# A change to a kernel

A Trainium2 kernel in Tile for eight cores. Each change is traced through the code before it is run; then its result is given, and at the end why.

## The inputs

From the reference program:

~~~python
D_MODEL = 1024
BATCH = 1
SEQ = 1024
DEPTH = 1
CHUNK = 64
MIX_W = D_MODEL
FOX_W = MIX_W // 2
LRU_W = MIX_W - FOX_W
FOX_HEADS = 8
FOX_HD = FOX_W // FOX_HEADS
LRU_BLOCKS = 8
LRU_BW = LRU_W // LRU_BLOCKS
LRU_C = 8.0
CONV_K = 4
D_FF = 4 * D_MODEL
Q_BLOCK = 128
LN_EPS = 1e-5
DN_ALPHA = (2.0 * DEPTH) ** 0.25
DN_BETA = (8.0 * DEPTH) ** -0.25
Q_OFF = 0
K_OFF = Q_OFF + FOX_W
V_OFF = K_OFF + FOX_W
LX_OFF = V_OFF + FOX_W
LG_OFF = LX_OFF + LRU_W
FG_OFF = LG_OFF + LRU_W
IN_COLS = FG_OFF + FOX_HEADS
kernel_name = "fox_rglru_macaron_deepnorm_block"
_drawn_inputs = setup_float32
def setup_float32(seed: int = 0) -> dict:
    key = jax.random.key(0)
    ks = iter(jax.random.split(key, 32))
    f32 = jnp.float32
    def nrm(shape, scale):
        return jax.random.normal(next(ks), shape, f32) * scale
    d_in, d_ff = D_MODEL ** -0.5, D_FF ** -0.5
    x = jax.random.normal(next(ks), (BATCH, SEQ, D_MODEL), f32)
    w_in = nrm((DEPTH, D_MODEL, IN_COLS), d_in)
    w_in = w_in.at[:, :, V_OFF:V_OFF + FOX_W].multiply(DN_BETA)
    a0 = jax.random.uniform(next(ks), (DEPTH, LRU_W), f32, 0.9, 0.999)
    p = a0 ** (1.0 / LRU_C)
    lru_lambda = jnp.log(p) - jnp.log1p(-p)
    return {
        "x": x,
        "ffn1_w_gate": nrm((DEPTH, D_MODEL, D_FF), d_in),
        "ffn1_w_up": nrm((DEPTH, D_MODEL, D_FF), d_in),
        "ffn1_w_down": nrm((DEPTH, D_FF, D_MODEL), d_ff * DN_BETA),
        "ln1_g": 1.0 + nrm((DEPTH, D_MODEL), 0.02),
        "ln1_b": nrm((DEPTH, D_MODEL), 0.02),
        "w_in": w_in,
        "b_forget": 3.0 + nrm((DEPTH, FOX_HEADS), 0.1),
        "conv_w": nrm((DEPTH, CONV_K, LRU_W), CONV_K ** -0.5),
        "conv_b": nrm((DEPTH, LRU_W), 0.02),
        "rg_wa": nrm((DEPTH, LRU_BLOCKS, LRU_BW, LRU_BW), LRU_BW ** -0.5),
        "rg_ba": nrm((DEPTH, LRU_BLOCKS, LRU_BW), 0.02),
        "rg_wx": nrm((DEPTH, LRU_BLOCKS, LRU_BW, LRU_BW), LRU_BW ** -0.5),
        "rg_bx": nrm((DEPTH, LRU_BLOCKS, LRU_BW), 0.02),
        "lru_lambda": lru_lambda,
        "w_out": nrm((DEPTH, MIX_W, D_MODEL), (MIX_W ** -0.5) * DN_BETA),
        "ln2_g": 1.0 + nrm((DEPTH, D_MODEL), 0.02),
        "ln2_b": nrm((DEPTH, D_MODEL), 0.02),
        "ffn2_w_gate": nrm((DEPTH, D_MODEL, D_FF), d_in),
        "ffn2_w_up": nrm((DEPTH, D_MODEL, D_FF), d_in),
        "ffn2_w_down": nrm((DEPTH, D_FF, D_MODEL), d_ff * DN_BETA),
        "ln3_g": 1.0 + nrm((DEPTH, D_MODEL), 0.02),
        "ln3_b": nrm((DEPTH, D_MODEL), 0.02),
    }
def setup_float32(seed=0):
    import zlib
    import numpy as np
    out = dict(_drawn_inputs(seed))
    spreads = {}
    factors = {'ln1_g': 2.671,
     'b_forget': 64.0,
     'rg_ba': 30.05,
     'rg_bx': 28.697,
     'ln2_g': 2.831,
     'ln2_b': 2.847,
     'ln3_g': 7.538,
     'ln3_b': 7.769}
    for name, (base, spread) in spreads.items():
        noise = np.random.default_rng([zlib.crc32(name.encode()), seed]).standard_normal(out[name].shape)
        drawn = base * np.exp(spread * noise) if base else spread * noise
        out[name] = __import__('jax').numpy.asarray(drawn.astype(out[name].dtype))
    for name, factor in factors.items():
        out[name] = (out[name] * factor).astype(out[name].dtype)
    return out
def setup_inputs():
    return {k: jnp.asarray(v).astype(jnp.bfloat16) for k, v in setup_float32(0).items()}
~~~

## The kernel

This version passes the check below.

~~~python
from concourse import mybir, bass, libnrt
import concourse.tile as tile
from concourse.kernels.custom_comms.operand import DstId, remote_transfer
BF = mybir.dt.bfloat16
F32 = mybir.dt.float32
AF = mybir.ActivationFunctionType
ALU = mybir.AluOpType
AX = mybir.AxisListType
POOL = mybir.EngineType.Pool
SYNC = mybir.DependencyInfo(mybir.DependencyClass.Sync, mybir.DependencyReason.DATA)
ALPHA = 2.0 ** 0.25
EPS = 1e-5
NEG = -1e30
SLOT = 322
class Estimate:
    TABLES = {AF.Tanh: 0, AF.Exp: 0, AF.Softplus: 1, AF.Sqrt: 2}
    SLOTS = {"f": 3, "y": 2, "m": 3}
    def __init__(self):
        self.free = {"pe": 9.0, "dve": 9.0, "act": 9.0, "pool": 9.0}
        self.done = {}
        self.used = {}
        self.avail = {}
        self.rings = {k: [] for k in self.SLOTS}
        self.table = 0
    def ready(self, name, eng):
        t, by = self.done.get(name, (0.0, eng))
        return t + (0.2 if by != eng else 0.0 if eng == "pe" else 0.12)
    def issue(self, eng, cost, write, reads, early=0.0):
        t = max([self.free[eng] + early, self.avail.get(write, 0.0)] + [self.ready(r, eng) for r in reads])
        t += cost
        self.free[eng] = t
        self.done[write] = (max(t, self.done.get(write, (0.0,))[0]), eng)
        for n in reads + [write]:
            self.used[n] = max(t, self.used.get(n, 0.0))
    def slot(self, tag):
        ring = self.rings[tag]
        return self.used.get(ring[-self.SLOTS[tag]], 0.0) if len(ring) >= self.SLOTS[tag] else 0.0
    def psum(self, pool, tag, *args, **kw):
        t = pool.tile(*args, tag=tag, **kw)
        self.avail[t[:].tensor.name] = self.slot(tag) + 0.2
        self.rings[tag].append(t[:].tensor.name)
        return t
    def send(self, src, busy, flight):
        t = max(self.free["pool"], self.ready(src.tensor.name, "pool")) + busy
        self.free["pool"] = t
        return t + flight
class Watched:
    def __init__(self, engine, name, est):
        self.engine, self.name, self.est = engine, name, est
    def __getattr__(self, op):
        call = getattr(self.engine, op)
        def issue(*args, **kw):
            result = call(*args, **kw)
            aps = [a for a in args if hasattr(a, "tensor")]
            out = kw["out"] if "out" in kw else aps.pop(0)
            aps += [v for k, v in kw.items() if k != "out" and hasattr(v, "tensor")]
            n = max([out.free_size()] + [a.free_size() for a in aps])
            early = 0.0
            if self.name == "pe":
                cost = 0.0005 * n + 0.002
            elif self.name == "act":
                cost = 0.05 + 0.00084 * n + (0.08 if len(aps) > 1 else 0)
                table = self.est.TABLES.get(kw.get("func"))
                if table is not None and table != self.est.table:
                    self.est.table, early = table, 1.28
            elif self.name == "pool":
                cost = 0.5 if kw.get("op") == ALU.pow else 0.05 + n * (0.0021 if op == "tensor_tensor" else 0.001)
            else:
                fast = all(a.dtype == BF for a in [out] + aps) and op in ("tensor_copy", "tensor_tensor")
                cost = 0.07 + n * (0.0022 if op == "tensor_tensor_scan" else 0.00053 if fast else 0.00104)
            self.est.issue(self.name, cost, out.tensor.name, [a.tensor.name for a in aps], early)
            return result
        return issue
def input_shard_spec():
    head = ("hbm", "core_a", "core_b")
    return {
        "ffn1_w_gate": (None, None, "hbm"),
        "ffn1_w_up": (None, None, "hbm"),
        "ffn1_w_down": (None, "hbm", None),
        "ffn2_w_gate": (None, None, "hbm"),
        "ffn2_w_up": (None, None, "hbm"),
        "ffn2_w_down": (None, "hbm", None),
        "b_forget": (None, "hbm"),
        "conv_w": (None, None, head),
        "conv_b": (None, head),
        "rg_wa": (None, head, None, None),
        "rg_ba": (None, head, None),
        "rg_wx": (None, head, None, None),
        "rg_bx": (None, head, None),
        "lru_lambda": (None, head),
    }
def core_of(arm, rank):
    dst = arm.logical - arm.logical % 8 + rank
    ph = libnrt.logical_to_physical_core_id(dst, node_id_4=arm.node_id_4, trn_type="TRN2")
    pa = libnrt.PhysicalAddress.from_phys(ph, node_id=arm.node_id_4)
    return pa, libnrt.get_dma_mask_from_physical(int(arm) % 128, ph)
def engines_from(arm, rank):
    src = arm.logical - arm.logical % 8 + rank
    ph = libnrt.logical_to_physical_core_id(src, node_id_4=arm.node_id_4, trn_type="TRN2")
    return bin(libnrt.get_dma_mask_from_physical(ph, int(arm) % 128)).count("1")
def pair_send(tc, cc, sem, dst, src):
    for arm in tc.SwitchCoreId([POOL], n=128):
        pa, mask = core_of(arm, (arm.logical % 8) ^ 1)
        cc.remote_dma(dst, src, remote_sem=sem, pid=pa.pnc, routing_id=pa.rid, dma_engine_mask=mask)
    cc.wait_inc(sem, 16, acquire=[dst])
def group_send(tc, cc, sem, *pairs):
    for arm in tc.SwitchCoreId([POOL], n=128):
        me = arm.logical % 8
        a, h = me >> 1, me & 1
        dests = []
        for b in range(4):
            pa, mask = core_of(arm, 2 * b + h)
            dests.append((bin(mask).count("1"), b, pa, mask))
        dests.sort(key=lambda t: (t[0], t[1]))
        used, lanes = 0, []
        for _, b, pa, mask in dests:
            take = 0
            for e in range(16):
                if mask >> e & 1 and not used >> e & 1 and bin(take).count("1") < 4:
                    take |= 1 << e
            assert bin(take).count("1") == 4
            used |= take
            lanes.append((b, pa, take))
        for dst, src in pairs:
            cc.remote_dma_fused(
                [
                    remote_transfer(
                        dst_ids=[DstId(rid=pa.rid, pnc=pa.pnc)],
                        dma_engine_mask=take,
                        remote_sem=sem.sem,
                        src=src[:, b, :],
                        dst=dst[:, a, :],
                    )
                    for b, pa, take in lanes
                ]
            )
    cc.wait_inc(sem, 16 * len(pairs), acquire=[dst for dst, _ in pairs])
def kernel(tc, ins, outs):
    nc = tc.nc
    est = Estimate()
    V, S, G, T = (Watched(e, n, est) for e, n in
                  ((nc.vector, "dve"), (nc.scalar, "act"), (nc.gpsimd, "pool"), (nc.tensor, "pe")))
    def when(*tiles):
        return max(est.ready(t[:].tensor.name, "") for t in tiles)
    clock = [0.0]
    def soon():
        return clock[0] + 0.2
    with (
        tc.sbuf_pool(name="const", bufs=1) as cp,
        tc.sbuf_pool(name="wts", bufs=12) as wp,
        tc.sbuf_pool(name="keep", bufs=1) as kp,
        tc.sbuf_pool(name="tmp", bufs=1) as tp,
        tc.psum_pool(name="pf", bufs=3) as pf,
        tc.psum_pool(name="py", bufs=2) as py,
        tc.psum_pool(name="pm", bufs=3) as pm,
    ):
        queue = []
        def load(out, in_, paced=True):
            ins = nc.sync.dma_start(out=out, in_=in_)
            if paced and len(queue) > 2:
                tc.add_manual_dep(ins.ins, queue[-3].ins.name, SYNC, reason="few loads ahead of an exchange")
            queue.append(ins)
        def load_gate_up(n):
            gu = []
            for c in range(4):
                pair = []
                for nm in ("gate", "up"):
                    d = ins[f"ffn{n}_w_{nm}"][0].rearrange("(k p) c -> p k c", p=128)
                    pair.append((wp.tile([128, 8, 512], BF, name=f"w{nm}{n}{c}", tag="w"), d))
                for lo in (0, 256):
                    for t, d in pair:
                        for k in (0, 4) if n == 2 else (0,):
                            e = k + 4 if n == 2 else 8
                            load(t[:, k:e, lo : lo + 256], d[:, k:e, c * 512 + lo : c * 512 + lo + 256], n == 2)
                        if n == 1 and not pids:
                            pids.append(nc.sync.partition_id())
                            load_x(0)
                if n == 1 and c == 0:
                    load_x(1)
                gu.append([t for t, _ in pair])
            return gu
        def load_down(n):
            d = ins[f"ffn{n}_w_down"][0].rearrange("(k p) c -> p k c", p=128)
            dn = []
            for col in range(2):
                for kh in range(2):
                    t = wp.tile([128, 8, 512], BF, name=f"wd{n}{col}{kh}", tag="w")
                    step = 2 if n == 2 else 4
                    for lo in range(0, 8, step):
                        load(t[:, lo : lo + step, :],
                             d[:, 8 * kh + lo : 8 * kh + lo + step, col * 512 : (col + 1) * 512], n == 2 or col > 0)
                    dn.append(t)
            return dn
        xs, pids = [], []
        def load_x(half):
            xr = kp.tile([128, 1024], BF, name=f"x{half}", tag=f"x{half}")
            load(xr[:], ins["x"][0][bass.ds((pids[0] // 2) * 128 + 512 * half, 128), :], False)
            xs.append(xr)
        loading = tc.manual_schedule(engines={mybir.EngineType.SP})
        loading.__enter__()
        w1 = (load_gate_up(1), load_down(1))
        wi = [cp.tile([128, 8, 2, 256], BF, name=f"wi{p}", tag=f"wi{p}") for p in range(2)]
        wv = cp.tile([128, 8, 260], BF, name="wv")
        w_in = ins["w_in"][0].rearrange("(k p) c -> p k c", p=128)
        hs = pids[0] % 2
        for k in (0, 4):
            load(wv[:, k : k + 4, 0:256], w_in[:, k : k + 4, bass.ds(hs * 256 + 1024, 256)])
        load(wv[:, :, 256:260], w_in[:, :, bass.ds(hs * 4 + 2560, 4)])
        for j, off in ((2, 1536), (3, 2048), (0, 0), (1, 512)):
            for k in (0, 4):
                load(wi[j // 2][:, k : k + 4, j % 2, :], w_in[:, k : k + 4, bass.ds(hs * 256 + off, 256)])
        lnrow = {}
        def norm_rows(i):
            for c in "gb":
                nm = f"ln{i}_{c}"
                lnrow[nm] = cp.tile([128, 1024], BF, name=f"row_{nm}", tag=f"row{c}")
                load(lnrow[nm][:], ins[nm][0:1, :].to_broadcast([128, 1024]))
        wo = cp.tile([128, 4, 1024], BF, name="wo")
        w_out = ins["w_out"][0]
        for lo, off in ((0, 0), (64, 512)):
            for c in (0, 512):
                load(wo[lo : lo + 64, :, c : c + 512],
                     w_out[bass.ds(hs * 256 + off, 256), c : c + 512].rearrange("(s p) c -> p s c", p=64))
        w2 = (load_gate_up(2), load_down(2))
        norm_rows(3)
        fin = []
        for i in range(2):
            fin.append(cp.tile([128, 4, 1024], BF, name=f"fin{i}", tag=f"wi{i}"))
            for b in range(4):
                load(fin[i][:, b, :], ins["x"][0][128 * b : 128 * b + 128, :])
        loading.__exit__(None, None, None)
        warm = cp.tile([128, 128], BF, name="warm")
        V.memset(warm[:], 0.0)
        ident = cp.tile([128, 128], BF, name="ident")
        nident = cp.tile([128, 128], BF, name="nident")
        maskq = cp.tile([128, 128], BF, name="maskq")
        maskk = cp.tile([128, 128], BF, name="maskk")
        tri = cp.tile([128, 128], F32, name="tri")
        last = cp.tile([128, 128], F32, name="last")
        hident = cp.tile([128, 128], BF, name="hident")
        for t, val in ((ident, 1.0), (nident, -1.0), (hident, 0.5)):
            V.memset(t[:], val)
            G.affine_select(out=t[:], in_=t[:], pattern=[[-1, 128]], compare_op=ALU.is_equal,
                            fill=0.0, base=0, channel_multiplier=1)
        V.memset(maskq[:], 0.0)
        G.affine_select(out=maskq[:], in_=maskq[:], pattern=[[-1, 128]], compare_op=ALU.is_ge,
                        fill=NEG, base=0, channel_multiplier=1)
        V.memset(maskk[:], 0.0)
        G.affine_select(out=maskk[:], in_=maskk[:], pattern=[[1, 128]], compare_op=ALU.is_ge,
                        fill=NEG, base=0, channel_multiplier=-1)
        V.memset(tri[:], -1.0)
        G.affine_select(out=tri[:], in_=tri[:], pattern=[[1, 128]], compare_op=ALU.is_ge,
                        fill=0.0, base=0, channel_multiplier=-1)
        V.memset(last[:], 1.0)
        G.affine_select(out=last[:], in_=last[:], pattern=[[0, 128]], compare_op=ALU.is_ge,
                        fill=0.0, base=-127, channel_multiplier=1)
        vec = cp.tile([40, 128], BF, name="vec")
        V.memset(vec[:], 0.0)
        for i, nm in enumerate(("ln1_g", "ln1_b", "ln2_g", "ln2_b")):
            nc.gpsimd.dma_start(out=vec[8 * i : 8 * i + 8, :], in_=ins[nm][0].rearrange("(k p) -> k p", p=128))
        for lo in (0, 64):
            nc.gpsimd.dma_start(out=vec[32:36, lo : lo + 64], in_=ins["conv_w"][0])
            nc.gpsimd.dma_start(out=vec[36:37, lo : lo + 64], in_=ins["conv_b"][:, :])
            nc.gpsimd.dma_start(out=vec[38:39, lo : lo + 64], in_=ins["lru_lambda"][:, :])
        nc.gpsimd.dma_start(out=vec[37:38, 0:64], in_=ins["rg_ba"][0])
        nc.gpsimd.dma_start(out=vec[37:38, 64:128], in_=ins["rg_bx"][0])
        wax = cp.tile([128, 128], BF, name="wax")
        nc.gpsimd.dma_start(out=wax[64:128, 0:64], in_=ins["rg_wa"][0, 0])
        nc.gpsimd.dma_start(out=wax[64:128, 64:128], in_=ins["rg_wx"][0, 0])
        bfor = cp.tile([128, 4], BF, name="bfor")
        nc.gpsimd.dma_start(out=bfor[:], in_=ins["b_forget"][0:1, :].to_broadcast([128, 4]))
        vecT = cp.tile([128, 40], F32, name="vecT")
        taps = cp.tile([128, 4, 64], BF, name="taps")
        hbias = cp.tile([128, 1], F32, name="hbias")
        csp = cp.tile([128, 2], F32, name="csp")
        lng = {1: vecT[:, 0:8], 2: vecT[:, 16:24]}
        lnb = {1: vecT[:, 8:16], 2: vecT[:, 24:32]}
        def vectors():
            vps = est.psum(pm, "m", [128, 40], BF, name="vps")
            T.transpose(vps[:, :], vec[:, :], ident[0:40, 0:40])
            V.tensor_copy(vecT[:], vps[:, :])
            V.tensor_scalar(out=hbias[:], in0=vecT[:, 37:38], scalar1=0.5, scalar2=0.0, op0=ALU.mult, op1=ALU.add)
            S.activation(out=csp[:, 0:1], in_=vecT[:, 38:39], func=AF.Softplus, scale=-1.0)
            table(AF.Tanh)
            for i, m in ((1, -8.0), (0, -4.0)):
                V.tensor_scalar(out=csp[:, i : i + 1], in0=csp[:, 0:1], scalar1=m, scalar2=0.0,
                                op0=ALU.mult, op1=ALU.add)
            for i in range(4):
                V.tensor_scalar(out=taps[64:128, i, :], in0=ident[64:128, 64:128],
                                scalar1=vecT[64:128, 32 + i : 33 + i], scalar2=0.0, op0=ALU.mult, op1=ALU.add)
        def two(shape, dt, name):
            return [kp.tile(shape, dt, name=f"{name}{i}") for i in range(2)]
        rf1 = two([128, 1024], BF, "rf1")
        rwo = [rf1[0], kp.tile([128, 1024], BF, name="rwo")]
        rf2 = rf1
        rz = two([128, 4, SLOT], BF, "rz")
        rc = two([128, 4, 2], BF, "rc")
        rm = two([128, 4, 128], BF, "rm")
        ka = kp.tile([128, 1024], BF, name="ka")
        qa = two([128, 512], BF, "qa")
        V.memset(ka[64:128, :], 0.0)
        V.memset(ka[96:97, :], 1.0)
        for t in qa:
            V.memset(t[64:128, :], 0.0)
            V.memset(t[64:67, :], 1.0)
        lxp = kp.tile([128, 3 + 1024], BF, name="lxp")
        V.memset(lxp[64:128, 0:3], 0.0)
        carry = two([128, 5], F32, "carry")
        V.memset(carry[0][:, 0:1], 0.0)
        hcarry = two([128, 1], F32, "hcarry")
        V.memset(hcarry[0][64:128, :], 0.0)
        halves = cp.tile([128, 1], F32, name="halves")
        V.memset(halves[:], -0.5)
        spare = cp.tile([1, 2], F32, name="spare")
        V.memset(spare[:], 0.25)
        ones4 = cp.tile([128, 4], F32, name="ones4")
        V.memset(ones4[:], 1.0)
        def to_columns(src, dst, g=None, b=None):
            p = [est.psum(pm, "m", [128, 4, 128], BF, name="tps") for _ in range(2)]
            for k in range(8):
                T.transpose(p[k // 4][:, k % 4, :], src[:, k * 128 : (k + 1) * 128], ident[:])
            if g is None:
                V.tensor_copy(dst[:, 0:4, :], p[0][:])
                S.copy(dst[:, 4:8, :], p[1][:])
            else:
                for k in range(4):
                    V.tensor_scalar(out=dst[:, k, :], in0=p[0][:, k, :], scalar1=g[:, k : k + 1],
                                    scalar2=b[:, k : k + 1], op0=ALU.mult, op1=ALU.add)
                    S.activation(out=dst[:, k + 4, :], in_=p[1][:, k, :], func=AF.Identity,
                                 scale=g[:, k + 4 : k + 5], bias=b[:, k + 4 : k + 5])
        def table(func):
            S.activation(out=spare[:, 1:2], in_=spare[:, 0:1], func=func)
        def gate_up(w, xT, hT, landed):
            def evacuate(i, ps):
                th = tp.tile([128, 256], F32, name="th", tag="th", bufs=2)
                S.activation(out=th[:], in_=ps[:, 0, :], func=AF.Tanh, scale=0.5)
                V.scalar_tensor_tensor(out=th[:], in0=th[:], scalar=1.0, in1=ps[:, 0, :],
                                       op0=ALU.add, op1=ALU.mult)
                V.scalar_tensor_tensor(out=hT[:, i * 256 : (i + 1) * 256], in0=th[:], scalar=0.25 / ALPHA,
                                       in1=ps[:, 1, :], op0=ALU.mult, op1=ALU.mult)
            waiting = []
            for i in range(8):
                c, bp = divmod(i, 2)
                while held and len(waiting) > 2:
                    yield soon()
                while len(waiting) > 2:
                    evacuate(*waiting.pop(0))
                if i > 2 and est.slot("f") > clock[0]:
                    yield est.slot("f")
                ps = est.psum(pf, "f", [128, 2, 256], F32, name="ps")
                for j in range(2):
                    for b in range(2):
                        blk = 2 * bp + b
                        for k in range(8):
                            T.matmul(ps[:, j, b * 128 : (b + 1) * 128],
                                     w[0][c][j][:, k, blk * 128 : (blk + 1) * 128], xT[:, k, :],
                                     start=k == 0, stop=k == 7)
                        if j == 0 and b == 0:
                            while waiting and not held:
                                evacuate(*waiting.pop(0))
                        yield landed(2 * i + j + b)
                waiting.append((i, ps))
            while held:
                yield soon()
            for one in waiting:
                evacuate(*one)
        def residual(y, xT, col):
            for k in range(4):
                T.matmul(y[:, k * 128 : (k + 1) * 128], xT[:, 4 * col + k, :], hident[:], start=k == 0, stop=False)
        def down(w, xT, hT, landed, spare_bank, col, out):
            pool, tag = (pf, "f") if spare_bank else (py, "y")
            y = est.psum(pool, tag, [128, 512], F32, name="y")
            residual(y, xT, col)
            for kb in range(16):
                T.matmul(y[:], hT[:, kb * 128 : (kb + 1) * 128], w[1][2 * col + kb // 8][:, kb % 8, :],
                         start=False, stop=kb == 15)
                if kb % 2 and kb < 15:
                    yield landed(16 + 4 * col + kb // 4 + 1)
            out.append(y)
        def reduce_pair(half, name, start, column, recv, out):
            late = name == "out" and half == 0
            while holder and not late:
                yield soon()
            if not late:
                holder.append(recv)
                cc, sems = start()
            snd = tp.tile([128, 1024], BF, name="snd", tag="snd", bufs=2)
            st = tp.tile([128, 2, 6], F32, name="st", tag="st", bufs=2)
            s = tp.tile([128, 1024], F32, name="s", tag="s", bufs=2)
            ys, landing = [], []
            for n in range(2):
                yield from column(n, ys)
                r = slice(n * 512, (n + 1) * 512)
                if n and name != "out":
                    held.append(1)
                yield when(ys[n])
                S.copy(snd[:, r], ys[n][:])
                yield when(snd)
                if not late:
                    pair_send(tc, cc, sems[n], recv[:, r], snd[:, r])
                    landing.append(est.send(snd[:], 0.9, 1.0))
            if late:
                while "ffn2" not in marks[1]:
                    yield soon()
                cc, sems = start()
                for n in range(2):
                    r = slice(n * 512, (n + 1) * 512)
                    pair_send(tc, cc, sems[n], recv[:, r], snd[:, r])
                    landing.append(est.send(snd[:], 0.9, 1.0))
            marks[half].add(name + " sent")
            for n in range(2):
                yield landing[n]
                r = slice(n * 512, (n + 1) * 512)
                V.tensor_tensor(out=s[:, r], in0=ys[n][:], in1=recv[:, r], op=ALU.add)
                V.bn_stats(out=st[:, n, :], in_=s[:, r])
            if not late:
                holder.clear()
            mv = tp.tile([128, 2], F32, name="mv", tag="mv", bufs=2)
            V.bn_aggr(out=mv[:], in_=st[:])
            rs = tp.tile([128, 4], F32, name="rs", tag="rs", bufs=2)
            V.tensor_scalar(out=rs[:, 2:3], in0=mv[:, 1:2], scalar1=EPS / ALPHA**2, scalar2=0.0,
                            op0=ALU.add, op1=ALU.add)
            G.tensor_tensor(out=rs[:, 0:1], in0=rs[:, 2:3], in1=halves[:, 0:1], op=ALU.pow)
            V.tensor_scalar(out=rs[:, 3:4], in0=mv[:, 0:1], scalar1=-1.0, scalar2=0.0, op0=ALU.mult, op1=ALU.add)
            G.tensor_tensor(out=rs[:, 1:2], in0=rs[:, 3:4], in1=rs[:, 0:1], op=ALU.mult)
            yield when(rs)
            if name == "out":
                V.scalar_tensor_tensor(out=s[:, 0:512], in0=s[:, 0:512], scalar=mv[:, 0:1],
                                       in1=lnrow["ln3_g"][:, 0:512], op0=ALU.subtract, op1=ALU.mult)
                out.extend((s, mv, rs))
                yield 0
                return
            xn = tp.tile([128, 1024], BF, name="xn", tag="xn", bufs=2)
            V.tensor_scalar(out=xn[:, 0:640], in0=s[:, 0:640], scalar1=mv[:, 0:1], scalar2=rs[:, 0:1],
                            op0=ALU.subtract, op1=ALU.mult)
            S.activation(out=xn[:, 640:1024], in_=s[:, 640:1024], func=AF.Identity, scale=rs[:, 0:1], bias=rs[:, 1:2])
            out.append(xn)
            marks[half].add(name + " rows")
            yield when(xn)
        def layer_norm_mid(i, xn, half, out):
            xT = kp.tile([128, 8, 128], BF, name=f"xT{i}{half}", tag=f"xT{half}")
            to_columns(xn, xT, lng[i], lnb[i])
            out.append(xT)
            held.clear()
            yield when(xT)
        def mix_in(cc, half, sems, xT, out):
            zs = kp.tile([128, 4, SLOT], BF, name=f"zs{half}", tag="zs")
            cs_ = tp.tile([128, 4, 2], BF, name="cs_", tag="cs_", bufs=2)
            G.memset(zs[:, :, 320:322], 1.0)
            vf = est.psum(pm, "m", [128, 260], F32, name="vf")
            for k in range(8):
                T.matmul(vf[:], xT[:, k, :], wv[:, k, :], start=k == 0, stop=k == 7)
            f = tp.tile([128, 12], F32, name="f", tag="f", bufs=2)
            V.tensor_tensor(out=f[:, 0:4], in0=vf[:, 256:260], in1=bfor[:], op=ALU.add)
            S.activation(out=f[:, 8:12], in_=f[:, 0:4], func=AF.Softplus, scale=-1.0)
            table(AF.Tanh)
            V.tensor_copy(zs[:, :, 256:320], vf[:, 0:256].rearrange("p (s c) -> p s c", s=4))
            marks[half].add("gates")
            yield 0
            r = rz[half]
            for part in (1, 0):
                zp = []
                for w in range(2):
                    z = est.psum(*((pm, "m") if half == 0 else (pf, "f")), [128, 2, 128], F32, name="zp")
                    for j in range(2):
                        for k in range(8):
                            T.matmul(z[:, j, :], wi[part][:, k, w, j * 128 : (j + 1) * 128],
                                     xT[:, k, :], start=k == 0, stop=k == 7)
                    zp.append(z)
                    if w == 0:
                        yield 0
                        if part == 0:
                            group_send(tc, cc, sems[0], (r[64:128, :, 0:256], zs[64:128, :, 0:256]), (rc[half][:], cs_[:]))
                            t1 = est.send(zs[:], 1.0, 1.2)
                            spawn(half, t1)
                    if part and w == 0:
                        cs = est.psum(pm, "m", [128, 4], F32, name="cs")
                        T.matmul(cs[:], tri[:], f[:, 8:12], start=True, stop=True)
                        V.tensor_copy(cs_[:].bitcast(F32), cs[:].unsqueeze(2))
                yield when(zp[1])
                lo = 64 * part
                for odd in range(2):
                    dst = zs[lo : lo + 64, odd:4:2, :]
                    if part == 0:
                        S.mul(dst[:, :, 0:128], zp[0][64 * odd : 64 * odd + 64], 0.125)
                    else:
                        S.copy(dst[:, :, 0:128], zp[0][64 * odd : 64 * odd + 64])
                    V.tensor_copy(dst[:, :, 128:256], zp[1][64 * odd : 64 * odd + 64])
                yield 0 if part else when(zs)
            group_send(tc, cc, sems[1], (r[0:64, :, 0:256], zs[0:64, :, 0:256]), (r[:, :, 256:322], zs[:, :, 256:322]))
            marks[half].add("z sent")
            out.append(est.send(zs[:], 1.0, 1.6))
            yield t1
        def forget_sums(half):
            c = rc[half][:].bitcast(F32)
            own = tp.tile([128, 4, 1], F32, name="c", tag="c", bufs=2)
            V.tensor_copy(own[:], c)
            tot = est.psum(pm, "m", [128, 4], F32, name="tot")
            T.matmul(tot[:], last[:], own[:, :, 0], start=True, stop=True)
            V.tensor_tensor_scan(out=carry[half][:, 1:5], data0=ones4[:], data1=tot[:], initial=carry[half][:, 0:1],
                                 op0=ALU.mult, op1=ALU.add)
            if half == 0:
                V.tensor_copy(carry[1][:, 0:1], carry[0][:, 4:5])
            neg = tp.tile([128, 4], F32, name="neg", tag="neg", bufs=2)
            V.scalar_tensor_tensor(out=neg[:], in0=carry[half][:, 0:4], scalar=-1.0, in1=own[:, :, 0],
                                   op0=ALU.mult, op1=ALU.subtract)
            t3 = tp.tile([128, 4, 3], BF, name="t3", tag="t3", bufs=2)
            V.tensor_copy(t3[:, :, 0], neg[:])
            V.tensor_tensor(out=neg[:], in0=neg[:], in1=t3[:, :, 0], op=ALU.subtract)
            V.tensor_copy(t3[:, :, 1], neg[:])
            V.tensor_tensor(out=t3[:, :, 2], in0=neg[:], in1=t3[:, :, 1], op=ALU.subtract)
            yield when(t3)
            rows = est.psum(pm, "m", [128, 512], F32, name="rows")
            for b in range(4):
                T.matmul(rows[64:67, b * 128 : (b + 1) * 128], t3[:, b, :], ident[:], start=True, stop=True)
            V.tensor_copy(ka[64:67, half * 512 : half * 512 + 512], rows[64:67, :])
        def lru(half, mix):
            r = rz[half]
            t0 = half * 512
            P = slice(64, 128)
            def t(name, dt=F32):
                return tp.tile([128, 512], dt, name=name, tag=name)
            V.tensor_copy(lxp[P, 3 + t0 : 3 + t0 + 512].rearrange("p (s c) -> p s c", s=4), r[P, :, 0:128])
            lg = r[P, :, 128:256]
            g = t("g")
            g4 = g[P, :].rearrange("p (s c) -> p s c", s=4)
            yield when(lxp)
            cu = est.psum(pf, "f", [128, 512], F32, name="cu")
            for j in range(4):
                T.matmul(cu[P, :], taps[P, j, :], lxp[P, t0 + j : t0 + j + 512], start=j == 0, stop=j == 3)
            u = t("u", BF)
            S.activation(out=u[P, :], in_=cu[P, :], func=AF.Identity, bias=vecT[P, 36:37])
            yield when(u)
            S.activation(out=g4, in_=lg, func=AF.Square)
            G.tensor_scalar(out=g[P, :], in0=g[P, :], scalar1=0.044715, scalar2=1.0, op0=ALU.mult, op1=ALU.add)
            G.tensor_tensor(out=g4, in0=g4, in1=lg, op=ALU.mult)
            gp = est.psum(pf, "f", [128, 512], F32, name="gp")
            T.matmul(gp[:], wax[P, :], u[P, :], start=True, stop=True)
            th = t("gth")
            S.activation(out=th[:], in_=gp[:], func=AF.Tanh, scale=0.5, bias=hbias[:])
            a = t("a")
            b = t("b")
            S.activation(out=b[P, :], in_=th[0:64, :], func=AF.Exp, scale=csp[0:64, 1:2], bias=csp[0:64, 1:2])
            yield when(th)
            V.tensor_scalar(out=b[P, :], in0=b[P, :], scalar1=-1.0, scalar2=-1.0, op0=ALU.mult, op1=ALU.max)
            S.activation(out=a[P, :], in_=th[0:64, :], func=AF.Exp, scale=csp[0:64, 0:1], bias=csp[0:64, 0:1])
            yield when(b)
            S.activation(out=g[P, :], in_=g[P, :], func=AF.Tanh, scale=0.7978845608028654)
            G.tensor_scalar(out=g[P, :], in0=g[P, :], scalar1=1.0, scalar2=0.5, op0=ALU.add, op1=ALU.mult)
            G.tensor_tensor(out=g4, in0=g4, in1=lg, op=ALU.mult)
            yield when(b)
            S.activation(out=b[P, :], in_=b[P, :], func=AF.Sqrt, bias=1.0)
            table(AF.Exp)
            V.scalar_tensor_tensor(out=th[P, :], in0=th[P, :], scalar=1.0, in1=u[P, :],
                                   op0=ALU.add, op1=ALU.mult)
            yield when(b, th)
            V.scalar_tensor_tensor(out=b[P, :], in0=b[P, :], scalar=0.5, in1=th[P, :], op0=ALU.mult, op1=ALU.mult)
            V.tensor_tensor_scan(out=b[P, :], data0=a[P, :], data1=b[P, :], initial=hcarry[half][P, 0:1],
                                 op0=ALU.mult, op1=ALU.add)
            if half == 0:
                V.tensor_copy(hcarry[1][P, :], b[P, 511:512])
            V.scalar_tensor_tensor(out=mix[P, :, :], in0=g4, scalar=1.0 / ALPHA,
                                   in1=b[P, :].rearrange("p (s c) -> p s c", s=4), op0=ALU.mult, op1=ALU.mult)
            marks[half].add("lru")
        def attention(half, mix, landing):
            r, q = rz[half], qa[half]
            k0 = half * 512
            yield from forget_sums(half)
            yield landing
            V.tensor_copy(q[0:64, :].rearrange("p (s c) -> p s c", s=4), r[0:64, :, 0:128])
            V.tensor_copy(ka[0:64, k0 : k0 + 512].rearrange("p (s c) -> p s c", s=4), r[0:64, :, 128:256])
            yield when(q, ka)
            mx = tp.tile([128, 8], F32, name="mx", tag="mx", bufs=2)
            mb = tp.tile([128, 4], BF, name="mb", tag="mb", bufs=2)
            for i in range(4):
                for ch in range(half + 1):
                    sp = est.psum(pm, "m", [128, 512], F32, name="sp")
                    n = 512 if ch < half else i * 128
                    lhs = q[0:67, i * 128 : (i + 1) * 128]
                    if n:
                        T.matmul(sp[:, 0:n], lhs, ka[0:67, ch * 512 : ch * 512 + n], start=True, stop=True)
                    if ch == half:
                        d = slice(n, n + 128)
                        T.matmul(sp[:, d], lhs, ka[0:67, k0 + n : k0 + n + 128], start=True, stop=False)
                        T.matmul(sp[:, d], ident[:], maskq[:], start=False, stop=True)
                        n += 128
                    V.reduce_max(out=mx[:, 2 * i + ch : 2 * i + ch + 1], in_=sp[:, 0:n], axis=AX.X)
                if half:
                    V.tensor_tensor(out=mx[:, 2 * i : 2 * i + 1], in0=mx[:, 2 * i : 2 * i + 1],
                                    in1=mx[:, 2 * i + 1 : 2 * i + 2], op=ALU.max)
                if i < 3:
                    yield est.slot("m")
            V.tensor_copy(mb[:], mx[:, 0:8:2])
            yield when(mb)
            mr = est.psum(pm, "m", [128, 512], F32, name="mr")
            for i in range(4):
                T.matmul(mr[96:97, i * 128 : (i + 1) * 128], mb[:, i : i + 1], nident[:], start=True, stop=True)
            S.copy(q[96:97, :], mr[96:97, :])
            yield when(q)
            pts = []
            for j in range(4 * half + 4):
                jj = j - 4 * half
                q0 = max(0, jj) * 128
                sp = est.psum(pm, "m", [128, 512], F32, name="sp")
                lhs = ka[0:97, j * 128 : (j + 1) * 128]
                if jj >= 0:
                    T.matmul(sp[:, q0 : q0 + 128], lhs, q[0:97, q0 : q0 + 128], start=True, stop=False)
                    T.matmul(sp[:, q0 : q0 + 128], ident[:], maskk[:], start=False, stop=True)
                    if q0 + 128 < 512:
                        T.matmul(sp[:, q0 + 128 : 512], lhs, q[0:97, q0 + 128 : 512], start=True, stop=True)
                else:
                    T.matmul(sp[:, :], lhs, q[0:97, :], start=True, stop=True)
                pt = tp.tile([128, 512], BF, name="pt", tag="pt", bufs=8)
                S.activation(out=pt[:, q0:512], in_=sp[:, q0:512], func=AF.Exp)
                pts.append(pt)
                yield est.slot("m") if j < 4 * half + 3 else when(pt)
            o = est.psum(pm, "m", [128, 4, 65], F32, name="o")
            for i in range(4):
                n = 4 * half + i + 1
                for j in range(n):
                    T.matmul(o[:, i, :], pts[j][:, i * 128 : (i + 1) * 128],
                             rz[j // 4][:, j % 4, 256:321], start=j == 0, stop=j == n - 1)
            rcp = tp.tile([128, 4], F32, name="rcp", tag="rcp", bufs=2)
            V.reciprocal(out=rcp[:], in_=o[:, :, 64])
            on = tp.tile([128, 4, 64], BF, name="on", tag="on", bufs=2)
            V.scalar_tensor_tensor(out=on[:], in0=o[:, :, 0:64], scalar=1.0 / ALPHA,
                                   in1=rcp[:].unsqueeze(2).to_broadcast([128, 4, 64]), op0=ALU.mult, op1=ALU.mult)
            yield when(on)
            ot = est.psum(pm, "m", [64, 4, 128], BF, name="ot")
            for i in range(4):
                T.transpose(ot[:, i, :], on[:, i, :], ident[:])
            V.tensor_copy(mix[0:64, :, :], ot[:])
        def mix_out(half, xT, landing, n, out):
            y = est.psum(py, "y", [128, 512], F32, name="yo")
            residual(y, xT, n)
            yield landing
            for s in range(4):
                T.matmul(y[:], rm[half][:, s, :], wo[:, s, n * 512 : (n + 1) * 512], start=False, stop=s == 3)
            out.append(y)
        def finish(cc, sems, half, s, mv, rs):
            ob = kp.tile([128, 1024], BF, name=f"ob{half}", tag=f"x{half}")
            xn = tp.tile([128, 1024], BF, name="xn", tag="xn", bufs=2)
            g, b = lnrow["ln3_g"], lnrow["ln3_b"]
            c0, c1 = slice(0, 512), slice(512, 1024)
            S.activation(out=xn[:, c1], in_=s[:, c1], func=AF.Identity, scale=rs[:, 0:1], bias=rs[:, 1:2])
            V.scalar_tensor_tensor(out=ob[:, c0], in0=s[:, c0], scalar=rs[:, 0:1], in1=b[:, c0],
                                   op0=ALU.mult, op1=ALU.add)
            for c, sem in ((c0, sems[0]), (c1, sems[1])):
                if c is c1:
                    V.tensor_tensor(out=ob[:, c], in0=xn[:, c], in1=g[:, c], op=ALU.mult)
                    V.tensor_tensor(out=ob[:, c], in0=ob[:, c], in1=b[:, c], op=ALU.add)
                for arm in tc.SwitchCoreId([POOL], n=128):
                    me = arm.logical % 8
                    a, hh = me >> 1, me & 1
                    rows = slice(64 * hh, 64 * hh + 64)
                    pa, mask = core_of(arm, 0)
                    cc.remote_dma(fin[half][rows, a, c], ob[rows, c], remote_sem=sem,
                                  pid=pa.pnc, routing_id=pa.rid, dma_engine_mask=mask)
                    if me == 0:
                        cc.wait_inc(sem, sum(engines_from(arm, k) for k in range(8)), acquire=[fin[half][:, :, c]])
            sent = G.memset(spare[:, 0:1], 0.25)
            for c in (c0, c1):
                store = nc.sync.dma_start(
                    out=outs[0][0][512 * half : 512 * half + 512, c].rearrange("(a p) d -> p a d", p=128),
                    in_=fin[half][:, :, c],
                )
                tc.add_manual_dep(store.ins, sent.ins.name, SYNC, reason="sends first")
        holder = []
        held = []
        mixs = [kp.tile([128, 4, 128], BF, name=f"mixs{i}", tag="mixs") for i in range(2)]
        stack = []
        def exchange(sems, bufs):
            if stack:
                stack.pop().__exit__(None, None, None)
            block = tc.collective(replica_groups=[list(range(8))], shared_outs=[t[:] for t in bufs], sems=sems)
            cc = block.__enter__()
            stack.append(block)
            return cc
        cc1 = exchange(7, (rf1[0], rf1[1], rc[0], rz[0], rm[0]))
        later = {}
        def second():
            if "2" not in later:
                later["2"] = exchange(7, (rwo[0], rc[1], rz[1], rm[1], rwo[1]))
            return later["2"]
        def third():
            if "3" not in later:
                later["3"] = exchange(8, (rf2[0], rf2[1], fin[0], fin[1]))
            return later["3"]
        def landed1(i):
            return 15.2 + 1.6 * i - 1.0
        def landed2(i):
            return 66 + 1.85 * i
        marks = [set(), set()]
        def ffn(n, half, xT, out):
            w, landed = ((w1, landed1), (w2, landed2))[n - 1]
            spare_bank = n == 2 and half == 0
            hT = tp.tile([128, 2048], BF, name=f"hT{n}{half}", tag="hT", bufs=2)
            yield from gate_up(w, xT, hT, landed)
            out.append(lambda col, l: down(w, xT, hT, landed, spare_bank, col, l))
        def chain(half):
            xT0 = kp.tile([128, 8, 128], BF, name=f"xT0{half}", tag=f"xT{half}")
            to_columns(xs[half], xT0)
            yield max(landed1(0), when(xT0))
            l = []
            yield from ffn(1, half, xT0, l)
            column, l, m = l[0], [], []
            def column1(n, out):
                yield from column(n, out)
                if half == 0 and n == 0:
                    vectors()
            yield from reduce_pair(half, "ffn1", lambda: (cc1, cc1.sems[4 * half : 4 * half + 2]), column1, rf1[half], l)
            marks[half].add("ffn1")
            yield from layer_norm_mid(1, *l, half, m)
            while half and "mixed" not in marks[0]:
                yield soon()
            cc, sems = (second(), second().sems[2:4]) if half else (cc1, cc1.sems[2:4])
            xT1 = xT = m[0]
            l = []
            yield from mix_in(cc, half, sems, xT, l)
            yield from attention(half, mixs[half], l[0])
            yield when(mixs[half])
            while "lru" not in marks[half]:
                yield soon()
            cc, sem = (second(), second().sems[4]) if half else (cc1, cc1.sems[6])
            group_send(tc, cc, sem, (rm[half][:], mixs[half][:]))
            marks[half].add("mixed")
            landing = est.send(mixs[half][:], 1.0, 1.2)
            while "ffn1 sent" not in marks[1]:
                yield soon()
            l, m = [], []
            def start2():
                return second(), second().sems[5 * half : 5 * half + 2]
            yield from reduce_pair(half, "mix", start2, lambda n, out: mix_out(half, xT1, landing, n, out),
                                   rwo[half], l)
            marks[half].add("out")
            yield from layer_norm_mid(2, *l, half, m)
            xT = m[0]
            marks[half].add("ffn2")
            l = []
            yield from ffn(2, half, xT, l)
            m = []
            def start():
                return third(), third().sems[4 * half : 4 * half + 2]
            yield from reduce_pair(half, "out", start, l[0], rf2[half], m)
            held.clear()
            cc = third()
            finish(cc, cc.sems[4 * half + 2 : 4 * half + 4], half, *m)
        def rank(h):
            half = h % 2
            return (("ffn1 sent" not in marks[half] or "ffn2" in marks[half]), half, -h)
        def spawn(half, at):
            running[half + 2] = lru(half, mixs[half])
            ready[half + 2] = at
        running, ready = {}, {0: 0.0, 1: 19.5}
        engines = {mybir.EngineType.PE, mybir.EngineType.DVE, mybir.EngineType.Activation}
        with tc.manual_schedule(engines=engines):
            wps = est.psum(pf, "f", [128, 512], F32, name="wps")
            for i in range(40):
                T.matmul(wps[:, 0:128], warm[:], warm[:], start=True, stop=True)
            running.update({h: chain(h) for h in range(2)})
            est.free["pe"] = 13.4
            while running:
                now = clock[0] = max(clock[0], est.free["pe"], min(ready.values()))
                h = min((h for h in running if ready[h] <= now + 0.05), key=rank)
                try:
                    ready[h] = next(running[h])
                except StopIteration:
                    del running[h], ready[h]
            stack.pop().__exit__(None, None, None)
~~~

## The check

Each version is built for the chip and then run in the instruction-level simulator with its race detector on. The run must end, and the outputs must be finite and agree with the reference within bounds. A version can fail by a data race, a semaphore race, a deadlock, NaN or inf, wrong values, a read of memory that it has not written, or a refusal by the build. The simulator fills memory that was never written with NaN and refuses most reads of bytes that still belong to an earlier tile. Tile gives a tile its slot at its first write; tiles of one tag take their slots in the order in which the code first writes them, while other ready work may be reordered; a deadlock over slots is found when the kernel is built.

## Change 1, to the kernel above

~~~diff
--- before.py
+++ after.py
@@ -330,24 +330,30 @@
                                  scale=g[:, k + 4 : k + 5], bias=b[:, k + 4 : k + 5])
         def table(func):
             S.activation(out=spare[:, 1:2], in_=spare[:, 0:1], func=func)
-        def gate_up(w, xT, hT, landed):
+        def gate_up(half, n, w, xT, hT, landed):
             def evacuate(i, ps):
+                while n == 1 and held or len(ending) > 1:
+                    yield soon()
+                ending.append(i)
                 th = tp.tile([128, 256], F32, name="th", tag="th", bufs=2)
                 S.activation(out=th[:], in_=ps[:, 0, :], func=AF.Tanh, scale=0.5)
+                yield when(th)
                 V.scalar_tensor_tensor(out=th[:], in0=th[:], scalar=1.0, in1=ps[:, 0, :],
                                        op0=ALU.add, op1=ALU.mult)
                 V.scalar_tensor_tensor(out=hT[:, i * 256 : (i + 1) * 256], in0=th[:], scalar=0.25 / ALPHA,
                                        in1=ps[:, 1, :], op0=ALU.mult, op1=ALU.mult)
-            waiting = []
+                full.discard(ps[:].tensor.name)
+                todo.discard(i)
+                ending.remove(i)
+            todo = set(range(8))
             for i in range(8):
                 c, bp = divmod(i, 2)
-                while held and len(waiting) > 2:
+                while len(est.rings["f"]) > 2 and est.rings["f"][-3] in full:
                     yield soon()
-                while len(waiting) > 2:
-                    evacuate(*waiting.pop(0))
-                if i > 2 and est.slot("f") > clock[0]:
+                if est.slot("f") > clock[0]:
                     yield est.slot("f")
                 ps = est.psum(pf, "f", [128, 2, 256], F32, name="ps")
+                full.add(ps[:].tensor.name)
                 for j in range(2):
                     for b in range(2):
                         blk = 2 * bp + b
@@ -355,27 +361,28 @@
                             T.matmul(ps[:, j, b * 128 : (b + 1) * 128],
                                      w[0][c][j][:, k, blk * 128 : (blk + 1) * 128], xT[:, k, :],
                                      start=k == 0, stop=k == 7)
-                        if j == 0 and b == 0:
-                            while waiting and not held:
-                                evacuate(*waiting.pop(0))
-                        yield landed(2 * i + j + b)
-                waiting.append((i, ps))
-            while held:
+                        if j + b < 2:
+                            yield landed(2 * i + j + b)
+                spawn(half + 10 * (i + 1), evacuate(i, ps), when(ps))
+                yield landed(2 * i + 2)
+            while todo:
                 yield soon()
-            for one in waiting:
-                evacuate(*one)
         def residual(y, xT, col):
             for k in range(4):
                 T.matmul(y[:, k * 128 : (k + 1) * 128], xT[:, 4 * col + k, :], hident[:], start=k == 0, stop=False)
         def down(w, xT, hT, landed, spare_bank, col, out):
             pool, tag = (pf, "f") if spare_bank else (py, "y")
+            while spare_bank and len(est.rings["f"]) > 2 and est.rings["f"][-3] in full:
+                yield soon()
             y = est.psum(pool, tag, [128, 512], F32, name="y")
+            if spare_bank:
+                full.add(y[:].tensor.name)
             residual(y, xT, col)
             for kb in range(16):
                 T.matmul(y[:], hT[:, kb * 128 : (kb + 1) * 128], w[1][2 * col + kb // 8][:, kb % 8, :],
                          start=False, stop=kb == 15)
                 if kb % 2 and kb < 15:
-                    yield landed(16 + 4 * col + kb // 4 + 1)
+                    yield max(landed(16 + 4 * col + kb // 4 + 1), when(hT) if kb == 13 else 0)
             out.append(y)
         def reduce_pair(half, name, start, column, recv, out):
             late = name == "out" and half == 0
@@ -413,6 +420,7 @@
                 r = slice(n * 512, (n + 1) * 512)
                 V.tensor_tensor(out=s[:, r], in0=ys[n][:], in1=recv[:, r], op=ALU.add)
                 V.bn_stats(out=st[:, n, :], in_=s[:, r])
+                full.discard(ys[n][:].tensor.name)
             if not late:
                 holder.clear()
             mv = tp.tile([128, 2], F32, name="mv", tag="mv", bufs=2)
@@ -472,7 +480,7 @@
                         if part == 0:
                             group_send(tc, cc, sems[0], (r[64:128, :, 0:256], zs[64:128, :, 0:256]), (rc[half][:], cs_[:]))
                             t1 = est.send(zs[:], 1.0, 1.2)
-                            spawn(half, t1)
+                            spawn(half + 2, lru(half, mixs[half]), t1)
                     if part and w == 0:
                         cs = est.psum(pm, "m", [128, 4], F32, name="cs")
                         T.matmul(cs[:], tri[:], f[:, 8:12], start=True, stop=True)
@@ -666,6 +674,8 @@
                 )
                 tc.add_manual_dep(store.ins, sent.ins.name, SYNC, reason="sends first")
         holder = []
+        full = set()
+        ending = []
         held = []
         mixs = [kp.tile([128, 4, 128], BF, name=f"mixs{i}", tag="mixs") for i in range(2)]
         stack = []
@@ -695,7 +705,7 @@
             w, landed = ((w1, landed1), (w2, landed2))[n - 1]
             spare_bank = n == 2 and half == 0
             hT = tp.tile([128, 2048], BF, name=f"hT{n}{half}", tag="hT", bufs=2)
-            yield from gate_up(w, xT, hT, landed)
+            yield from gate_up(half, n, w, xT, hT, landed)
             out.append(lambda col, l: down(w, xT, hT, landed, spare_bank, col, l))
         def chain(half):
             xT0 = kp.tile([128, 8, 128], BF, name=f"xT0{half}", tag=f"xT{half}")
@@ -748,9 +758,9 @@
         def rank(h):
             half = h % 2
             return (("ffn1 sent" not in marks[half] or "ffn2" in marks[half]), half, -h)
-        def spawn(half, at):
-            running[half + 2] = lru(half, mixs[half])
-            ready[half + 2] = at
+        def spawn(h, stage, at):
+            running[h] = stage
+            ready[h] = at
         running, ready = {}, {0: 0.0, 1: 19.5}
         engines = {mybir.EngineType.PE, mybir.EngineType.DVE, mybir.EngineType.Activation}
         with tc.manual_schedule(engines=engines):
~~~

### Trace

1. The hunks, in order.
- `gate_up` takes `half, n`. `evacuate` becomes a generator: it gates on `held` (for `n == 1`) and on `ending`, issues the Tanh, yields, then issues two DVE ops on `th` (tag "th", 2 slots) and `hT`.
- The `waiting` list becomes `todo` and `full`. A PSUM "f" allocation (3 slots, one bank each) now waits while `est.rings["f"][-3] in full`.
- `evacuate` is spawned under key `half + 10 * (i + 1)`, and the final loop waits on `todo`.
- `down` gets the `full` gate for the spare bank, and `when(hT)` at `kb == 13`.
- `reduce_pair` discards `ys[n]` from `full`.
- The `lru` spawn passes its generator, and `spawn` takes a key.
- `full` and `ending` are created.
No semaphore, DMA, shape or operand changes.

2. Names. `full` and `ending` are assigned after `holder`, before any chain runs, so the closures find them. `lru(half, mixs[half])` in `mix_in` is reached only from a chain, after `mixs` exists. The keys 10..81 have the parity of `half`, so `rank`'s `h % 2` is right. They do not meet 0..3.

3. Could a key be reused while its generator is alive? Tile i of ffn2 uses the same key as tile i of ffn1. `todo.discard(i)` is followed only by `ending.remove(i)` and the return, so `StopIteration` deletes the key in that same `next`. `while todo` precedes ffn2, so no live key is overwritten.

4. Does any read of `hT` come before its write is issued? Trip i=0 writes columns 0:256, i=3 writes 768:1024, i=7 writes 1792:2048. `down` starts after `todo` is empty, so all eight writes precede its first matmul in program order, and Tile draws the read-after-write edges. Every spawned evacuation has `yield landed(2 * i + 2)` after it, and before it the matmuls with `stop=k == 7` for all four quarters. The tile is complete before Tanh reads it. The values are those of the old expression.

5. PSUM groups: each 128-column quarter runs its whole k loop between yields. No second group opens in that bank mid-accumulation, and interleaved work uses other tiles. The zero region that the Trainium skill gives for `first_mm`, the whole 2 KiB bank, clears bits and not data; finished quarters keep their sums. Tile orders same-bank accesses by different engines, so evacuation does not collide.

6. `th` slots. `len(ending) > 1` allows two evacuations between Tanh and their DVE tail. With A and B open, a third starts only after one ended in program order, so a slot has its release already issued. Since `rank` uses `-h`, B may end and C start before A's tail. If slots rotated strictly, C's Tanh would wait for A's tail on DVE. That tail depends only on A's Tanh, earlier on ACT, and A's finished matmuls. It would stick only if DVE first met an op waiting on C's Tanh or on ACT work behind C. A free slot from B removes even that.

7. `held` for ffn1. It is set before half 0's second copy and cleared in `layer_norm_mid`, which uses the "m" tag and not "f". Chain 1 then stops with at most three full tiles, spinning on `soon()`. Each spin adds 0.2 to the clock while chain 0 advances. After the clear, evacuations run where chain 0 yields a future time, such as `when(xT)` and `when(zp[1])`. The first pass starts two, later ones finish them and the third. `lru` 0 starts at `t1`, after the send and its flight, so `cu` and `gp` should find those tiles evacuated.

8. Can the gate be passed and then go stale? After the `full` loop, `if est.slot("f") > clock[0]: yield est.slot("f")` may let the other chain allocate, moving `[-3]` to a tile still in `full`. At that point the chain doing the check has no open tile, and the other chain had none when it allocated its own. The tile now at `[-3]` therefore has its matmuls earlier on PE. Its Tanh and DVE tail need no later PE work, so the PE wait ends unless ACT or DVE first meets an op waiting on PE work behind the new tile.

9. `lru` 1 against chain 0's ffn2: `cu` and `gp` have no `full` gate. One stuck order is a tile whose Tanh is issued after `gth` while `gp` must take that tile's bank. `gp` comes after `yield when(u)`, about a microsecond after `cu`. Evacuations outrank chain 0's next chunk, and the attention stage yields `est.slot("m")`, leaving gaps. In addition `cu` is already read by `u`, so its bank is free for `gp`. A cycle is possible but unlikely.

10. `zp` of half 1 uses "f" too. It runs just after half 0 is "mixed", while chain 0 is still in `mix_out` and its reduction. Chain 1's ffn1 tiles are done because `todo` was emptied. No `full` tile stands in the ring there.

11. The `y` tiles of half 0's ffn2. y0 enters `full` and leaves only after y1 is computed. If two further "f" tiles fell between them, `est.rings["f"][-3]` would be y0 and `down` would spin for ever, since only `reduce_pair` after y1 discards y0. Can chain 1 allocate twice in that window? Column 0 yields `landed2(17)` to `landed2(20)`, 97.45 to 103. By rough addition, chain 1 reaches ffn2 only about 100 or later, after attention and its reduction. Once those times are past, chain 0 outranks chain 1 and keeps PE. The future yields left are `when(ys[0])` and `when(snd)`, about one or two 0.53 µs chunks of chain 1. Two allocations need a complete four-chunk tile between them. One ps between gives `[.., y0, ps]`, and y1 passes. The exact estimate cannot be formed on paper, so this remains the main hazard.

12. After y1, chain 1 may wait on y0 or y1 in `full`. Chain 0 needs only `"ffn2" in marks[1]`, set before chain 1's gate_up, so y0 and y1 are discarded after `landing`. If chain 1 arrives later, its attention path uses "m" and "y". The wait ends either way.

13. `when(hT)` at `kb == 13` moves only the estimated ready time. Removing `while held` affects ffn2, where half 0 uses pf banks and no held bank. Python ordering stays in step across cores, as no choice depends on the core.

14. Weighing. No value, read or semaphore fault appears. Deadlock is the only serious class, through step 11 (a build that never ends) or step 9 (a slot cycle), and both need unlikely interleavings. The riskiest new access is y1's allocation while y0 is in `full`; what closes it is `rank` preferring half 0 together with the short `when` yields. The forecast is a pass.

Verdict before the run: it passes the check (chance of passing: 70 in 100).

### Result

The version passed the check.

## Why change 1 passed

A near version deadlocked:

~~~text
concourse.bass_interp.DeadlockException: Deadlock detected!
Tile zs1_2857 (needed by I-2859, InstMemset from kernel.py::53) is waiting for a slot of tag 'zs' of pool 'keep' (bufs=1); all of that tag's slots are held by zs0_1275.
Tile th_1273 (needed by I-1274, InstActivation from kernel.py::53) is waiting for a slot of tag 'th' (without tag= or offset=, a tile's tag is its name) of pool 'tmp' (bufs=2); all of that tag's slots are held by th_1269, th_1271.
[cut]
~~~

From that version to this one:

~~~diff
--- before.py
+++ after.py
@@ -333,6 +333,7 @@
         def gate_up(half, n, w, xT, hT, landed):
             def evacuate(i, ps):
-                while n == 1 and held:
+                while n == 1 and held or len(ending) > 1:
                     yield soon()
+                ending.append(i)
                 th = tp.tile([128, 256], F32, name="th", tag="th", bufs=2)
                 S.activation(out=th[:], in_=ps[:, 0, :], func=AF.Tanh, scale=0.5)
@@ -344,4 +345,5 @@
                 full.discard(ps[:].tensor.name)
                 todo.discard(i)
+                ending.remove(i)
             todo = set(range(8))
             for i in range(8):
@@ -674,4 +676,5 @@
         holder = []
         full = set()
+        ending = []
         held = []
         mixs = [kp.tile([128, 4, 128], BF, name=f"mixs{i}", tag="mixs") for i in range(2)]
~~~

The weak place is tag "th": `bufs=2`, while `evacuate` now yields between the Tanh that first writes `th` and the two DVE ops that read it last. Without a cap, several evacuations can be suspended there together.

The near version shows what follows. Its gate was only `while n == 1 and held`. Its message reports th_1273 (I-1274, an InstActivation) waiting for a slot, with both slots held by th_1269 and th_1271: a third first write issued while two tiles were still unfinished. Likely, the readers that would free those two were issued later, behind work that waits on ACT, which issues in the written order under `manual_schedule`. The zs1 line is likely a consequence, since zs0 is not yet released; the rest is cut.

The passing version adds `or len(ending) > 1`, with `ending.append(i)` before the tile and `ending.remove(i)` after the second DVE op. No yield lies between the check and the append. So whenever a third Tanh is issued, at most one other `th` has its readers still unissued, and a slot's last reader is already in the order.

The rule, that a tile takes its slot at its first write and tiles of a tag are first written in code order, comes from the section "The check"; the deadlock itself comes from the message.

On a chip. No chip run of this version is shown, and a pass in the simulator leaves that open.

The trace in hindsight. The forecast was right. Step 6 decided it: `len(ending) > 1` caps open `th` tiles at the two slots, and the near version's message shows the cap is needed.

Steps 7, 9 and 11 rest partly on estimated times: "should find those tiles evacuated", "possible but unlikely", "cannot be formed on paper". The pass settles that the build ends and that neither the spin on y0 nor a cycle over "f" occurs in this schedule. Steps 11 and 14 ranked y1's allocation riskiest; no run shown fails there, while the one shown fails on "th".

To carry over. When a helper that ran in one piece becomes a generator yielding between a tile's first write and its last read, check that the number of instances suspended there is capped at that tag's `bufs`, with no yield between the cap's check and its update.
